# A change to a kernel

A Trainium2 kernel in Tile. Each change is traced through the code before it is run; then its result is given, and at the end why.

## The inputs

From the reference program:

~~~python
D_MODEL = 2048
BATCH = 1
SEQ = 256
DEPTH = 2
ATTN_WIDTH = D_MODEL // 2
DIFF_HEAD_DIM = 64
DIFF_HEADS = ATTN_WIDTH // (2 * DIFF_HEAD_DIM)
S5_WIDTH = D_MODEL // 2
S5_GROUP = 16
S5_GROUPS = S5_WIDTH // S5_GROUP
S5_STATE = 64
IN_WIDTH = 3 * ATTN_WIDTH + S5_WIDTH
MIX_WIDTH = ATTN_WIDTH + S5_WIDTH
Q_BLOCK = 128
RWKV_HEAD = 64
RWKV_HEADS = D_MODEL // RWKV_HEAD
DECAY_LORA = 96
AAA_LORA = 96
GATE_LORA = 256
D_FF = -(-8 * D_MODEL // (3 * 256)) * 256
N_EVEN = (DEPTH + 1) // 2
N_ODD = DEPTH // 2
RMS_EPS = 1e-6
GN_EPS = 64e-5
F32 = jnp.float32
kernel_name = "hybrid_diffattn_s5_rwkv7_sandwich"
~~~

The reference program's inputs, by name, type and shape:

~~~text
x: float32 [1, 256, 2048]
norm_gains: float32 [2, 4, 2048]
ev_w_in: float32 [1, 2048, 4096]
ev_lambda_qk: float32 [1, 4, 64]
ev_attn_subln: float32 [1, 128]
ev_s5_lambda_re: float32 [1, 64, 64]
ev_s5_lambda_im: float32 [1, 64, 64]
ev_s5_log_dt: float32 [1, 64]
ev_s5_b_re: float32 [1, 64, 64, 16]
ev_s5_b_im: float32 [1, 64, 64, 16]
ev_s5_c_re: float32 [1, 64, 16, 64]
ev_s5_c_im: float32 [1, 64, 16, 64]
ev_s5_d: float32 [1, 64, 16]
ev_s5_w_glu: float32 [1, 1024, 1024]
ev_w_out: float32 [1, 2048, 2048]
od_mu: float32 [1, 6, 2048]
od_w_r: float32 [1, 2048, 2048]
od_w_k: float32 [1, 2048, 2048]
od_w_v: float32 [1, 2048, 2048]
od_w0: float32 [1, 2048]
od_w1: float32 [1, 2048, 96]
od_w2: float32 [1, 96, 2048]
od_a0: float32 [1, 2048]
od_a1: float32 [1, 2048, 96]
od_a2: float32 [1, 96, 2048]
od_g1: float32 [1, 2048, 256]
od_g2: float32 [1, 256, 2048]
od_k_k: float32 [1, 2048]
od_k_a: float32 [1, 2048]
od_r_k: float32 [1, 32, 64]
od_ln_w: float32 [1, 2048]
od_ln_b: float32 [1, 2048]
od_w_o: float32 [1, 2048, 2048]
ffn_w_gate: float32 [2, 2048, 5632]
ffn_w_up: float32 [2, 2048, 5632]
ffn_w_down: float32 [2, 5632, 2048]
~~~

## The kernel

This version passes the check below. Parts that the changes do not touch are left out, as marked.

~~~python
import math
from contextlib import ExitStack, contextmanager
import numpy as np
import concourse.bass as bass
import concourse.tile as tile
from concourse import mybir
F32 = mybir.dt.float32
F32R = mybir.dt.float32r
BF16 = mybir.dt.bfloat16
I32 = mybir.dt.int32
AF = mybir.ActivationFunctionType
ALU = mybir.AluOpType
PSUM = bass.MemoryType.PSUM
DRAM = bass.MemoryType.DRAM
P = 128
T = 256
DM = 2048
KD = DM // P
DFF = 5632
KF = DFF // P
CB = 8
NBLK = 6208
GP = 4
NG = 16 // GP
C = 64
NC_ = T // C
LC = 32
HP = 1000
S5P = 1000
ATP = 3000
MID = 3000
# ... lines 32 to 38 stand in the diff
S2 = 6
FE = 24
FI = 20
LAG = 2
LX = ((0, 2), (0, 0), (2, 2), (1, 0), (4, 4), (2, 0), (8, 4), (12, 4))
W0 = 54
XP = 20000
SET = 0
OH = 5
F1, F2, F3 = 5, 7, 9
NW = DM // 512
NF = DFF // 512
LATE = 4
W1, W2, W3, W4 = 8, 55, 16, 20
TR = 6
PINNED = (mybir.EngineType.Activation, mybir.EngineType.DVE, mybir.EngineType.Pool)
MP = ((1, 4, 7, 10, 13), (1, 4, 7, 10, 13), (1, 4, 7, 10, 13))
NR = 7
BE = "a"
NB = 1
GE = 'kr'
PG = 'r'
GW = True
SP = (1, 2, 3)
L0, LI, LS, LO, LA0, LA1, LA2, LA3 = 78, 6, 28, 4, 2, 28, 8, 15
SEQ = (("v", 0), ("q", 0), ("u", 4), ("u", 5), ("q", 1), ("q", 2), ("u", 6), ("u", 7), ("q", 3), ("q", 4), ("v", 1),
       ("q", 5), ("q", 6), ("q", 7))
def _cols(v):
    v = np.asarray(v, np.float32).reshape(-1)
    return np.ascontiguousarray(v.reshape(-1, P).T)
def _const_global(i):
    ident = np.eye(P, dtype=np.float32)
    ones = np.ones((P, P), np.float32)
    gains = np.concatenate([_cols(i["norm_gains"][l, j]) for l in range(2) for j in range(4)], 1)
    return [("ident", ident), ("ones", ones), ("gains", gains)]
def _pairs(v):
    return np.ascontiguousarray(np.asarray(v, np.float32).reshape(32, P).T)
def _const_even(i):
    q = np.arange(P)[:, None]
    k = np.arange(T)[None, :]
    d = (P + q - k).astype(np.float32)
    dist = np.where(d >= 0, d, np.float32(1e30)).astype(np.float32)
    lq = np.broadcast_to(np.asarray(i["ev_lambda_qk"][0], np.float32).reshape(1, -1), (P, 256))
    ldt = np.repeat(np.asarray(i["ev_s5_log_dt"][0], np.float32), 64)
    return [
        ("dist", dist),
        ("lq", lq),
        ("subln", np.asarray(i["ev_attn_subln"][0], np.float32).reshape(P, 1)),
        ("s5d", _cols(i["ev_s5_d"][0])),
        ("lre", _pairs(i["ev_s5_lambda_re"][0])),
        ("lim", _pairs(i["ev_s5_lambda_im"][0])),
        ("ldt", _pairs(ldt)),
    ]
def _const_odd(i):
    s = np.arange(64)[:, None]
    t = np.arange(64)[None, :]
    m = np.concatenate([(s < t), (s <= t)], 1).astype(np.float32)
    reset = np.ones((P, T), np.float32)
    reset[:, ::C] = 0.0
    ind = np.kron(np.eye(2, dtype=np.float32), np.ones((64, 1), np.float32))
    out = [("mask", np.concatenate([m, m], 0)), ("reset", reset), ("ind", ind),
           ("mh", np.full((P, 2 * GP), -0.5, np.float32))]
    for n in ("w0", "a0", "k_k", "k_a", "r_k"):
        out.append((n, _cols(i["od_" + n][0])))
    return out
def _ln_rows(i):
    r = np.stack([np.asarray(i["od_" + n][0], np.float32) for n in ("ln_w", "ln_b")])
    return np.ascontiguousarray(np.broadcast_to(r, (P, 2, DM)))
def _const_rows(i):
    r = np.asarray(i["norm_gains"], np.float32)
    r = np.concatenate([r[l, j] for l in range(2) for j in (1, 2, 3)])[None]
    return [("rows", np.ascontiguousarray(np.broadcast_to(r, (P, r.shape[1]))))]
def _const_x(i):
    x = np.asarray(i["x"][0], np.float32)
    return [("x", np.ascontiguousarray(x.reshape(2, P, DM).transpose(1, 0, 2).reshape(P, 2 * DM)))]
def _const_mix(i):
    return [("mu", np.concatenate([_cols(i["od_mu"][0, j]) for j in range(6)], 1))]
CONST_SETS = {"cg": _const_global, "ce": _const_even, "co": _const_odd, "cm": _const_mix, "cr": _const_rows, "cx": _const_x}
def _layout(fn, i):
    parts = fn(i)
# ... lines 119 to 170 left out
class Prog:
# ... lines 172 to 260 left out
    def unpin(self):
        traced = self.nc.cur_bb.bb.instructions
        start = next(k for k in reversed(range(len(traced))) if traced[k] is self.mark) + 1
# ... lines 264 to 326 left out
    def n_outer(self, w, m, zH, zL=None, ks=None, ps=None, mid=None):
        self.lab(w + str(m // 4))
        ps = self.pg() if ps is None else ps
        ks = list(ks if ks is not None else range(len(zH)))
        for a, k in enumerate(ks):
            self.mmb(ps, w, k, m, zH[k], zL and zL[k], a == 0, a == len(ks) - 1)
            if mid and a == len(ks) * 3 // 4:
                mid()
        return ps[:, :T]
    def tile(self, w, m, zH, zL, ks=None):
        self.lab(w + str(m // 4))
        ps = self.pg()
        ks = list(ks if ks is not None else range(len(zH)))
# ... lines 340 to 455 left out
    def wide(self, w, n, zH, zL, ks, pss, nb=4, hook=None, first=True, last=True):
        ks = list(ks)
# ... lines 458 to 490 left out
    def seam(self, out, R, part=None, x=None):
        def post(t, i, ps):
# ... lines 493 to 496 left out
            if t and i == NW - 1:
                traced = self.nc.cur_bb.bb.instructions
                self.late.append(traced[next(k for k in reversed(range(len(traced))) if traced[k] is end) + 1:])
# ... lines 500 to 667 left out
    def mid(self):
        return self.tc.high_priority(offset=MID)
    def even(self):
        nc, v, gp = self.nc, self.nc.vector, self.nc.gpsimd
        with self.phase("ev"):
# ... lines 673 to 695 left out
            for k in range(KD):
                us = next(steps)
# ... lines 698 to 804 left out
            for d in main():
                n += d
                for side in sides:
                    while side[0] <= n:
                        side[0] = n + next(side[1], 1e9)
# ... lines 810 to 991 left out
    def attn(self, ce, lam, h, q, k, vt, oH, oL, st):
# ... lines 993 to 1030 left out
        po = self.pb()
        self.mm(po[:, :P], pts[:, :P], vt[:, 0])
        self.mm(po[:, P:T], pts[:, P:T], vt[:, 0], True, False)
        self.mm(po[:, P:T], pts[:, T:], vt[:, 1], False, True)
# ... lines 1035 to 1037 left out
        for s in range(2):
            nc.scalar.activation(on[:, s * P:s * P + P], po[:, s * P:s * P + P], AF.Square, accum_out=ms[:, s:s + 1])
        v.tensor_scalar(mse, ms, 1.0 / 128, 1e-5, op0=ALU.mult, op1=ALU.add)
        nc.gpsimd.tensor_tensor(r2, mse, self.mhalf, op=ALU.pow)
        for s in range(2):
            nc.scalar.activation(on[:, s * P:s * P + P], po[:, s * P:s * P + P], AF.Copy, scale=r2[:, s:s + 1])
# ... lines 1044 to 1183 left out
    def rwkv(self, x, macc):
# ... lines 1185 to 1187 left out
        with self.phase("od") as po:
            with self.phase("odb"):
                xs = [self.dram([P, DM]) for _ in range(2)]
                co = {}
                vv = self.rwkv_keys(co, po, xs, x, m)
            with self.phase("odc"):
                self.alias = {"gr": "ft", "j": "T"}
                macc = self.rwkv_values(co, po, vv)
# ... lines 1196 to 1210 left out
        co.update(w0h=w0h, a0h=a0h, hka=hka, oka=oka, pc=pc)
# ... lines 1212 to 1226 left out
    def rwkv_keys(self, co, po, xs, x, m):
# ... lines 1228 to 1245 left out
        def mixes(j):
            HL = self.arr("MX", 8, 16, F32R, po), self.arr("MX", 8, 16, F32R, po)
# ... lines 1248 to 1250 left out
        mx = lambda: self.arr("MX", 8, 16, F32, po)
        rr = self.arr("MX", 8, 16, F32R, po), self.arr("MX", 8, 16, F32R, po)
# ... lines 1253 to 1274 left out
                    v.scalar_tensor_tensor(ts[i], h[k + i], mu1[:, k + i:k + i + 1], ts[i], op0=ALU.mult, op1=ALU.add)
                r = [self.split(rr[0][k + i], rr[1][k + i], ts[i], lag=True) for i in range(2)]
            return lambda: [a() for a in r]
        self.strict = True
        self.due()
        R0, R1 = self.rest()
        norm(0, 0, v)
        turn(0, 0)
        c = len(self.order) // CB
        norm(1, 0, v)
        turn(1, 0)
        self.warm(W4)
        norm(0, 1)
        a = mix2(0)
        norm(1, 1)
        a()
        b = mix2(2)
        b()
        self.fetch(c + 1)
        rs = None
        for q in range(4):
            for k in range(4 * q, 4 * q + 4):
                if k == 4 * q + 1 and q < 3:
                    for t in range(2):
                        turn(t, q + 1)
                    if q < 2:
                        for t in range(2):
                            norm(t, q + 2)
                    a = mix2(4 * q + 4)
                    a()
                    b = mix2(4 * q + 6)
                    b()
                    if q == 0:
                        self.unpin()
                rs = next(steps)
        self.strict = False
        for t in range(2):
            nc.sync.dma_start(xs[t][:], x[t])
        Rd = [self.dram([P, T])[:] for _ in range(16)]
        def evac_r(j, ps):
            t = self.tmp("KR")
            with self.hi():
                nc.scalar.copy(t, ps)
            nc.sync.dma_start(Rd[j], t)
        for j in range(NR):
            evac_r(j, rs[j])
        hid = self.xslots(F32R)
        for n, w, j in ((2, "g1", 5), (1, "a1", 4), (0, "w1", 1)):
            H = mx()
            for k in range(KD):
                mix1(j, k, H[k], k in MP[n])
            for i in range(2 if n == 2 else 1):
                ps = self.n_outer(w, i, H)
                t = self.tmp("m")
                if n == 2:
                    nc.scalar.activation(t, ps, AF.Tanh, scale=0.5)
                    v.tensor_scalar(t, t, 0.5, 0.5, op0=ALU.mult, op1=ALU.add)
                elif n == 0:
                    nc.scalar.activation(t, ps, AF.Tanh)
                self.split(hid[:, n + i], hid[:, 4 + n + i], ps if n == 1 else t)
        self.rwkv_consts(co)
        co["bd"] = [self.slot(f"bd{i}", 1, shape=[P, NC_, 2, C]) for i in range(NB)]
        for t in co["bd"]:
            for i in range(2):
                gp.memset(t[64 * i:64 * i + 64, :, 1 - i], 0.0)
        for j in range(NR, 16):
            if j == KM:
                kk = mixes(2)
            evac_r(j, self.n_outer("wr", j, *rr))
        Vs = self.xslots(shape=[P, 2, 2, 512])
        for j in range(16):
            if j % 2 == 0:
                gw = [(w, k, m) for m in (j, j + 1) for w, k in (("w2", 0), ("a2", 0), ("g2", 0), ("g2", 1))]
                gw = [self.block(*a, pool=GW) for a in gw]
                E = self.slot("H", 4, shape=[P, 2, NC_, 2, 2, C])
                E = [self.gates(co, hid, j + i, Rd[j + i], gw[4 * i:], E[:, i]) for i in range(2)]
            with self.tc.high_priority(offset=PM):
                self.pair(co, kk, j, E[j % 2])
            if j == VM:
                vv = mixes(3)
# ... lines 1355 to 1370 stand in the diff
        g, p = j // GP, j % GP
        col = lambda n: co[n][:, j:j + 1]
        ch = lambda a: a.rearrange("p (c s) -> p c s", c=NC_)
        self.lab(f"gates{j}")
        r = self.tmp("r")
        nc.sync.dma_start(r, Rd)
        ps = self.pb()
        lora = lambda o, w, i, a, b: (self.mm(o, w[0], hid[:, i], a, False), self.mm(o, w[0], hid[:, 4 + i], False, False),
                                      self.mm(o, w[1], hid[:, i], False, b))
        lora(ps[:, :T], gw[0], 0, True, True)
        lora(ps[:, T:], gw[1], 1, True, True)
        ld, ta, Pv, iv = (self.tmp("m") for _ in range(4))
        with self.hi():
            nc.scalar.activation(ld, ps[:, :T], AF.Tanh, scale=0.5, bias=col("w0h"))
            nc.scalar.activation(ta, ps[:, T:], AF.Tanh, scale=0.5, bias=col("a0h"))
        e = -math.exp(-0.5) / 2
        nc.scalar.activation(ld, ld, AF.Identity, bias=1.0)
        v.tensor_tensor_scan(ld, co["reset"], ld, 0.0, op0=ALU.mult, op1=ALU.add)
        nc.scalar.activation(Pv, ld, AF.Exp, scale=e)
        nc.scalar.activation(iv, ld, AF.Exp, scale=-e)
        gp.memset(E[:, :, 0, 0, 0:1], 1.0)
        nc.scalar.activation(E[:, :, 0, 0, 1:], ch(ld)[:, :, :C - 1], AF.Exp, scale=e)
        nc.scalar.copy(co["pc"][:, j].unsqueeze(2), ch(Pv)[:, :, C - 1:C])
        kf = self.tmp("m")
        nc.scalar.activation(kf, ta, AF.Identity, scale=col("hka"), bias=col("oka"))
        v.scalar_tensor_tensor(E[:, :, 1, 0], ch(ta), 1.0, ch(iv), op0=ALU.add, op1=ALU.mult)
        (gp if "k" in GE else v).tensor_tensor(E[:, :, 1, 1], ch(kf), ch(iv), op=ALU.mult)
        rk = self.tmp("rk")
        v.scalar_tensor_tensor(rk, r, col("r_k"), kf, op0=ALU.mult, op1=ALU.mult)
        (gp if "r" in GE else v).tensor_tensor(E[:, :, 0, 1], ch(r), ch(Pv), op=ALU.mult)
        ps = self.pb()
        for i in range(2):
            lora(ps[:, :T], gw[2 + i], 2 + i, i == 0, i == 1)
        t = self.tmp("m")
        with self.hi():
            nc.scalar.copy(t, ps[:, :T])
        nc.sync.dma_start(co["G"][g][:, p], t)
        return E, rk
    def pair(self, co, kk, j, E):
        nc, v = self.nc, self.nc.vector
        g, p, hf, j8 = j // GP, j % GP, j // 8, j % 8
        col = lambda n: co[n][:, j:j + 1]
        ch = lambda a: a.rearrange("p (c s) -> p c s", c=NC_)
        E, rk = E
        ps = self.n_outer("wk", j, *kk)
        self.lab(f"pair{j}")
        k = self.tmp("KR")
        with self.hi():
            nc.scalar.copy(k, ps)
        sq = self.tmp("m")
        nc.scalar.activation(sq, k, AF.Square, scale=col("k_k"))
        for i in range(2):
            o = E[:, :, i, 0]
            v.scalar_tensor_tensor(o, ch(k), col("nhk" if i else "k_k"), o, op0=ALU.mult, op1=ALU.mult)
        (nc.gpsimd if "k" in PG else v).tensor_tensor(E[:, :, 1, 1], ch(k), E[:, :, 1, 1], op=ALU.mult)
        (nc.gpsimd if "r" in PG else v).tensor_tensor(rk, rk, k, op=ALU.mult)
        nc.sync.dma_start(co["CH"][g][:, :, :, p].rearrange("p c a b t -> p (c a) (b t)"),
                          E.rearrange("p c a b t -> p (c a) (b t)"))
        ps = self.pa()
        for c_ in range(NC_):
            self.mm(ps[0:C, c_:2 * NC_:NC_], sq[:, c_ * C:(c_ + 1) * C], co["ind"])
        for t_ in range(2):
            self.mm(ps[:, 8 + 2 * t_:10 + 2 * t_], rk[:, t_ * P:(t_ + 1) * P], co["ind"])
        d = co["d"][0:C, hf, j8 * 8:j8 * 8 + 8]
        v.tensor_scalar(d, ps[0:C, 0:8], 1e-24, None, op0=ALU.max)
        v.reciprocal(d, d)
        v.tensor_copy(co["bon"][:, j].rearrange("p t h -> p (t h)"), ps[:, 8:12])
        ak = self.tmp("ak", [P, 2, NC_, C])
        bd = co["bd"][j % len(co["bd"])]
        for h in range(2):
            hr = slice(64 * h, 64 * h + 64)
            if BE == "a":
                nc.scalar.copy(bd[hr, :, h], E[hr, :, 0, 0])
            else:
                nc.gpsimd.tensor_copy(bd[hr, :, h], E[hr, :, 0, 0])
        ps = self.pa().rearrange("p (c h t) -> p c h t", c=NC_, h=2)
        for c_ in range(NC_):
            self.mm(ps[:, c_], E[:, c_, 1].rearrange("p b t -> p (b t)"), bd[:, c_].rearrange("p h t -> p (h t)"))
        v.tensor_tensor(ak, ps.rearrange("p c h t -> p h c t"),
                        co["mask"][:, :C].unsqueeze(1).unsqueeze(1).to_broadcast([P, 2, NC_, C]), op=ALU.mult)
        nc.sync.dma_start(co["AK"][hf][:, j8 * 8:j8 * 8 + 8], ak.rearrange("p h c t -> p (h c) t"))
    def inverse(self, co, po, hf):
        self.lab(f"inv{hf}")
        nc, v = self.nc, self.nc.vector
        AK, Tf = co["AK"][hf], co["Tf"][hf]
        tile_ = lambda: self.slot("XI", 2, shape=[P, 1024], pool=po)
        B = 32
        X, XT = tile_(), tile_()
        Xv, XTv = (a.rearrange("p (a b) -> p a b", b=B) for a in (X, XT))
        ps = self.pb()
        d = co["d"][0:C, hf]
        for b in range(2):
            self.mm(ps[64 * b:64 * b + 64, :64], d, self.ident[:64, :64])
            nc.sync.dma_start(Xv[64 * b:64 * b + 64], AK[B * b:B * b + B, :, B * b:B * b + B].rearrange("s i t -> i s t"))
        dl = self.slot("dl", 2, shape=[P, B], pool=po)
        for b in range(2):
            nc.scalar.copy(dl[64 * b:64 * b + 64], ps[64 * b:64 * b + 64, B * b:B * b + B])
        v.tensor_tensor(Xv, Xv, dl.unsqueeze(2).to_broadcast([P, B, B]), op=ALU.mult)
        for s in range(1, B - 1):
            n = B - 1 - s
            a = Xv[:, 0:s, s:s + 1].to_broadcast([P, s, n])
            b = Xv[:, s:s + 1, s + 1:].to_broadcast([P, s, n])
            w = XTv[:, 0:s, 0:n]
            v.tensor_tensor(w, a, b, op=ALU.mult)
            v.tensor_tensor(Xv[:, 0:s, s + 1:], Xv[:, 0:s, s + 1:], w, op=ALU.add)
        v.memset(X[:, 0:1024:B + 1], 1.0)
        for b in range(2):
            nc.sync.dma_start(Tf[B * b:B * b + B, :, B * b:B * b + B].rearrange("s i t -> i s t"), Xv[64 * b:64 * b + 64])
        v.tensor_tensor(XTv[:64], Xv[:64].rearrange("p a b -> p b a"),
                        dl[:64].unsqueeze(2).to_broadcast([64, B, B]), op=ALU.mult)
        Td = self.dram([64, 1024])
        nc.sync.dma_start(Td[:], XT[:64])
        return Td
    def inverse2(self, co, po, hf, Td):
        self.lab(f"invb{hf}")
        nc = self.nc
        AK, Tf = co["AK"][hf], co["Tf"][hf]
        B = 32
        A, W = (self.slot("XI", 2, shape=[P, 2, 16, B], pool=po) for _ in range(2))
        for q in range(4):
            r, i = slice(B * q, B * q + B), slice(16 * q, 16 * q + 16)
            nc.sync.dma_start(A[r, 0], AK[0:B, i, B:2 * B])
            nc.sync.dma_start(A[r, 1], Td[i].rearrange("i (t s) -> t i s", s=B))
            nc.sync.dma_start(W[r, 0], Tf[B:2 * B, i, B:2 * B])
        yield
        self.lab(f"invb{hf}")
        ps = self.pb()
        for i in range(16):
            for q in range(4):
                r = slice(B * q, B * q + B)
                self.mm(ps[r, i * B:(i + 1) * B], A[r, 0, i], A[r, 1, i])
        nc.scalar.copy(W[:, 1].rearrange("p a b -> p (a b)"), ps)
        yield
        self.lab(f"invb{hf}")
        ps = self.pb()
        for i in range(16):
            for q in range(4):
                r = slice(B * q, B * q + B)
                self.mm(ps[r, i * B:(i + 1) * B], W[r, 1, i], W[r, 0, i])
        nc.scalar.copy(A[:, 0].rearrange("p a b -> p (a b)"), ps)
        for q in range(4):
            r, i = slice(B * q, B * q + B), slice(16 * q, 16 * q + 16)
            nc.sync.dma_start(Tf[0:B, i, B:2 * B], A[r, 0])
    def values(self, vv, g, V, w="wv", col=None, wait=None, st=None):
        zH, zL = vv
        pss = [self.pg(), self.pg()]
        for k in range(KD):
            h, l = self.blocks(w, k, GP * g)
            for t in range(2):
                self.lab(f"{w}{g}")
                ts = slice(t * P, t * P + P)
                self.mm(pss[t], zH[k][:, ts], h, k == 0, False)
                self.mm(pss[t], zH[k][:, ts], l, False, False)
                self.mm(pss[t], zL[k][:, ts], h, False, k == KD - 1)
                yield 2
        if wait:
            yield from wait()
            st["v"] = V = self.slot("V", 1, shape=[P, 2, 512])
            st["vn"] += 1
        with self.hi():
            if col is not None:
                for t in range(2):
                    self.nc.scalar.activation(V[:, t], pss[t], AF.Copy, scale=col[:, t:t + 1])
            else:
                self.nc.scalar.copy(V[:, 0], pss[0])
                self.nc.vector.tensor_copy(V[:, 1], pss[1])
    def rwkv_values(self, co, po, vv):
        nc, v, gp = self.nc, self.nc.vector, self.nc.gpsimd
        vv, Vs = vv
        oT = []
        for n in ("QB", "VB"):
            co[n] = [self.slot(n + str(i), 1, shape=[P, GP, 2, C]) for i in range(2)]
            for t in co[n]:
                for h in range(2):
                    gp.memset(t[64 * h:64 * h + 64, :, 1 - h], 0.0)
        part = self.halves([self.xslots(), self.mslots()])
        V = [Vs[:, g % 2] for g in range(NG)]
        def work():
            for w, g in FILL:
                if w == "v":
                    yield from self.values(vv, g, V[g])
                    have.append(g)
                else:
                    while done[0] < 2 * g + 2:
                        yield 0
                    yield from self.wo(oT, g, part)
        fills, owed, have, done = work(), [0.0], [0], [0]
        def fill(n):
            owed[0] += n
            while owed[0] > 0:
                d = next(fills, 0)
                if not d:
# ... lines 1563 to 1583 stand in the diff
            while c == NC_ - 1 and g + 1 < NG and g + 1 not in have:
                fill(1)
            nxt = self.chunk(co, g, c, cur, nxt, fill, i2)
            if late and late[0][0] <= s - LAG:
                end()
            if c % 2:
                with self.mid():
                    late.append((s, self.finish(co, g, c // 2, Y, V[g], cur) + (oT[g],)))
            cur = nxt
        fill(FE)
        while late:
            end()
        fill(1000)
        out = Prog.Out(self, [self.halves([self.mslots()])[0], part[1]], 1, 1)
        self.run(self.wo(oT, NG - 1, part, out))
        self.warm(W1)
        self.strict = False
        return out
    def wo(self, oT, g, part, out=None):
        zH, zL = ({g * GP + p: oT[g][:, a + p] for p in range(GP)} for a in (0, GP))
        ks = range(g * GP, g * GP + GP)
        for n in range(NW - 1 if out else NW):
            pss, cs = [self.pg(), self.pg()], slice(n * 512, n * 512 + 512)
            yield from self.wide("wo", 4 * n, zH, zL, ks, pss)
            if out:
                out.add(pss, n, part)
                continue
            with self.hi():
                for t in range(2):
                    if g == 0:
                        self.nc.scalar.copy(part[t][:, cs], pss[t])
                    else:
                        self.nc.vector.tensor_tensor(part[t][:, cs], pss[t], part[t][:, cs], op=ALU.add)
        if out:
            steps = []
            for n in range(NW - 1, NW):
                out.ready(n)
                pss = [self.pg(), self.pb()]
                steps += [(k, 4 * n, pss, k == ks[0], k == ks[-1]) for k in ks]
            self.R0 = []
            yield from self.skew("wo", zH, zL, steps,
                                 post=self.seam(out, lambda t: self.R0.append(out.R(t)),
                                                lambda t, i: [(0, part[t][:, 512 * i:512 * i + 512])]))
    def chunk_in(self, co, g, c, Vs):
        self.lab(f"pre{g}")
        nc, v = self.nc, self.nc.vector
        hf, NH, x0 = g // 2, 2 * GP, (g % 2) * 2 * GP
        hr = [slice(0, 64), slice(64, 128)]
        ix = lambda a: a.rearrange("p (x c) t -> p x c t", c=NC_)
        Tt = self.tmp("T", [C, NH, C])
        nc.sync.dma_start(Tt, ix(co["Tf"][hf])[:, x0:x0 + NH, c])
        CH = self.tmp("CH", [P, 2, GP, 2, C])
        nc.sync.dma_start(CH, co["CH"][g][:, c])
        QB, VB = co["QB"][(g * NC_ + c) % 2], co["VB"][(g * NC_ + c) % 2]
        MV = self.tmp("MV", [P, GP, 2, C])
        e = 64 * (c % 2)
        vs = Vs[g][e:e + 64, c // 2].rearrange("p (j h i) -> p j h i", h=2, i=C)
        ak = ix(co["AK"][hf])[64:P, x0:x0 + NH, c].rearrange("t (j h) s -> t j h s", h=2)
        for h in range(2):
            nc.sync.dma_start(QB[hr[h], :, h], co["CH"][g][hr[h], c, 0, :, 1])
            nc.sync.dma_start(MV[hr[h], :, 0], ak[:, :, h])
            nc.scalar.copy(VB[hr[h], :, h], vs[:, :, h])
        ps = self.pa()
        for p in range(GP):
            self.mm(ps[:, p * P:(p + 1) * P], CH[:, 1, p].rearrange("p b t -> p (b t)"), QB[:, p].rearrange("p h t -> p (h t)"))
        MU = self.tmp("MU", [C, GP, 2, C])
        pv = ps.rearrange("p (j h t) -> p j h t", h=2, t=C)
        mask = lambda r: co["mask"][r, C:].unsqueeze(1)
        v.tensor_tensor(MU.rearrange("p j h t -> p (j h) t"), ps[0:C].rearrange("p (x t) -> p x t", t=C),
                        mask(hr[0]).to_broadcast([C, NH, C]), op=ALU.mult)
        for h in range(2):
            v.tensor_tensor(MV[hr[h], :, 1], pv[64:P, :, h], mask(hr[1]).to_broadcast([C, GP, C]), op=ALU.mult)
        uv = self.tmp("uv", [P, 512])
        nc.scalar.copy(uv[64:P], Vs[g][e:e + 64, c // 2])
        tk = None
        if c < NC_ - 1:
            tk = self.tmp("tk", [P, 512])
            ps = self.pa()
            for p in range(GP):
                self.pe(nc.tensor.transpose(ps[:, p * P:(p + 1) * P], CH[:, 1, p].rearrange("p b t -> p (b t)"), self.ident))
# ... lines 1664 to 1672 left out
    def chunk(self, co, g, c, I, nxt, fill, i2):
# ... lines 1674 to 1679 left out
        with self.mid():
# ... lines 1681 to 1690 left out
            if i2:
                next(i2)
        fill(F1)
        with self.mid():
# ... lines 1695 to 1700 left out
            if i2:
                next(i2)
        fill(F2)
        with self.mid():
# ... lines 1705 to 1722 left out
            if i2:
                next(i2, None)
            nxt = nxt() if nxt else None
        fill(F3)
# ... lines 1727 to 1810 left out
~~~

## The check

Each version is built for the chip and then run in the instruction-level simulator with its race detector on. The run must end, and the outputs must be finite and agree with the reference within bounds. A version can fail by a data race, a semaphore race, a deadlock, NaN or inf, wrong values, a read of memory that it has not written, or a refusal by the build. The simulator fills memory that was never written with NaN and refuses most reads of bytes that still belong to an earlier tile. Tile gives a tile its slot at its first write; tiles of one tag take their slots in the order in which the code first writes them, while other ready work may be reordered; a deadlock over slots is found when the kernel is built.

## Change 1, to the kernel above

~~~diff
--- before.py
+++ after.py
@@ -32,7 +32,6 @@
 KM = 11
 PM = 0
 I0 = 8
-I1 = 16
 VM = 6
 FILL = (("v", 1), ("v", 2), ("v", 3), ("o", 0), ("o", 1), ("o", 2))
 STRICT = True
@@ -1355,16 +1354,10 @@
             if j == I0:
                 with self.mid():
                     iv = self.inverse(co, po, 0)
-            if j == I1:
-                with self.mid():
-                    list(self.inverse2(co, po, 0, iv))
-        if I1 > 15:
-            with self.mid():
-                list(self.inverse2(co, po, 0, iv))
         for _ in self.values(vv, 0, Vs[:, 0]):
             pass
         with self.mid():
-            co["iv"] = self.inverse(co, po, 1)
+            co["iv"] = [iv, self.inverse(co, po, 1)]
         return vv, Vs
     def gates(self, co, hid, j, Rd, gw, E):
         nc, v, gp = self.nc, self.nc.vector, self.nc.gpsimd
@@ -1563,21 +1556,29 @@
                     break
                 owed[0] -= d
         self.strict = STRICT
+        i2 = self.inverse2(co, po, 0, co["iv"][0])
         with self.mid():
+            next(i2)
+        fill(FI // 2)
+        with self.mid():
+            next(i2)
             cur = self.chunk_in(co, 0, 0, V)
+        fill(FI // 4)
+        with self.mid():
+            list(i2)
         late = []
         def end():
             with self.mid():
                 self.finish2(co, *late.pop(0)[1])
             done[0] += 1
-        fill(FI)
+        fill(FI // 4)
         for s in range(NG * NC_):
             g, c = s // NC_, s % NC_
             if c == 0:
                 oT.append(self.slot("MX", 8, F32R, pool=po))
             cur["Y"] = self.tmp("Y", [P, 512]) if c % 2 == 0 else Y
             Y = cur["Y"]
-            i2 = self.inverse2(co, po, 1, co["iv"]) if s == S2 else None
+            i2 = self.inverse2(co, po, 1, co["iv"][1]) if s == S2 else None
             nxt = None
             if s + 1 < NG * NC_:
                 nxt = lambda: self.chunk_in(co, (s + 1) // NC_, (s + 1) % NC_, V)
~~~

### Trace

1. Hunks in order.
 - Constant `I1` is removed.
 - In the keys phase, both `inverse2(co, po, 0, iv)` calls go. `co["iv"]` becomes a list of `iv` and the result of `inverse(co, po, 1)`.
 - In `rwkv_values`, a generator `i2` for half 0 is created and advanced in three places. `chunk_in(co, 0, 0, V)` now sits after its second advance, and `fill(FI)` becomes 10, 5 and 5.
 - The loop's `i2` for half 1 now takes `co["iv"][1]`.
 - Touched: tag `XI`, the `pb` PSUM tiles, `AK[0]`, `Tf[0]` and two `Td` buffers.

2. Names. Does any use of `I1` survive? The printed uses were the two removed tests. `iv` is bound at `j == I0` (8), inside the loop `range(16)`, that is 0..15, so it exists when the list is built. `co["iv"][0]` and `co["iv"][1]` are the `Td` DRAM tensors that `inverse` returns, and `inverse2` reads `Td[i]`. The types match.

3. Tag `XI`. `inverse` takes X and XT; `inverse2` takes A and W, also 4 KiB per partition (2*16*32*4 bytes). The old order was inverse(0), inverse2(0), inverse(1), inverse2(1). The new order is inverse(0), inverse(1), inverse2(0), inverse2(1). Does anything of half 0 need its X after inverse(1) takes the slots? `inverse` ends with `nc.sync.dma_start(Td[:], XT[:64])` and with X sent to `Tf`; `inverse2` reloads from `AK`, `Td` and `Tf`. No earlier XI tile is read again, so the rotation has no cycle on these lines.

4. Half 1. `S2` is 6, so `i2` is advanced three times inside chunk s = 6: two plain `next(i2)` and one `next(i2, None)`. Its last DMA is therefore traced in chunk 6. Half 1 is first read by `chunk_in` for s = 8 (g = 2, hf = 1), which is called within chunk 7. The write comes first.

5. Half 0, generator stages. Before its first `yield`, `inverse2` loads A and W. Between the first and second `yield`, it does the first product and the copy to `W[:, 1]`. After the second `yield` come the second product, the copy to `A[:, 0]`, and `nc.sync.dma_start(Tf[0:B, i, B:2 * B], A[r, 0])`. The first `next(i2)` runs stage one and the second runs stage two. Stage three runs only in `list(i2)`.

6. Is `chunk_in` deferred? Its result is used as `cur["Y"] = ...`, so it is an ordinary call that returns a mapping, not a generator. It traces at once `nc.sync.dma_start(Tt, ix(co["Tf"][hf])[:, x0:x0 + NH, c])`. With g = 0 and c = 0: hf = 0, x0 = 0, NH = 8. The read covers partitions 0..63 and columns 0..63 of entries i = 0, 4, ..., 28.

7. Overlap with stage three. For q = 0 the late write covers i = 0..15, for q = 1 i = 16..31, always rows 0..31 and columns 32..63. Every one of the eight entries read contains such a block. The read is traced after stage two and before stage three.

8. Could the scheduler still place the write first? Tile orders accesses by traced program order, so this pair is a write after a read and the DMA into `Tf` is held behind the read. No race arises: the read always gets the older bytes. The old code traced all of `inverse2(0)` in the keys phase, ahead of `chunk_in`; that ordering is what was removed.

9. What are the older bytes? `Tf` is viewed as `"s i t -> i s t"` in DMAs. The Trainium skill says an SBUF side of a DMA takes its partition from dim 0 only, so such a view fits DRAM, and `Tf` is taken as DRAM. `inverse` writes only the two diagonal blocks `[B*b:B*b+B, :, B*b:B*b+B]`. The upper right block has one printed writer, stage three. The lower left block must be filled by a line not printed; whether that line also clears the upper right one cannot be seen. On the printed lines the block is unwritten, and the simulator holds NaN there. If it was zeroed, the values are finite and the inverse lacks its off-diagonal block.

10. Later trips. `chunk_in` for s = 1 (c = 1) is called inside chunk 0, after `list(i2)`, so it reads a complete `Tf[0]`. s = 7 is similar, and s = 15 uses half 1. Only g = 0, c = 0 is wrong, but it covers eight heads, and a chunk's state feeds the later chunks. The lines that consume `Tt` are left out.

11. Remaining place: fills. `fill(FI // 2)` runs before `late` and `end` are bound, but `work` uses only `have`, `done`, `oT`, `part` and `V`, all set earlier. The sum 10 + 5 + 5 equals `FI` = 20. Nothing further follows from this.

12. Weighing. The stale read of `Tf[0]` is certain on every schedule, and steps 2, 3, 4 and 11 show nothing met earlier. A pass would need the upper right block not to matter, yet it is computed for this read. On the printed writers, the load of `Tt` reads NaN, so NaN is the forecast. Wrong finite values are the close alternative if an unprinted line zeroes all of `Tf`, and an unwritten-read report is another name for the same read.

Verdict before the run: it produces NaN or inf (chance of passing: 4 in 100).

### Result

The version produced NaN or inf.

~~~text
NonfiniteError: dr1189_11631 has 8192 nan elements, 25%
~~~

## Why change 1 failed

Another version passed the same check. Against the failing version:

~~~diff
--- before.py
+++ after.py
@@ -1562,16 +1562,17 @@
         fill(FI // 2)
         with self.mid():
             next(i2)
-            cur = self.chunk_in(co, 0, 0, V)
         fill(FI // 4)
         with self.mid():
             list(i2)
+        fill(FI // 4)
+        with self.mid():
+            cur = self.chunk_in(co, 0, 0, V)
         late = []
         def end():
             with self.mid():
                 self.finish2(co, *late.pop(0)[1])
             done[0] += 1
-        fill(FI // 4)
         for s in range(NG * NC_):
             g, c = s // NC_, s % NC_
             if c == 0:
~~~

The rule comes from the code: all of `Tf[0]` must be written before `chunk_in` loads it, and an order that follows the trace cannot supply a write traced later.

The failing version calls `chunk_in(co, 0, 0, V)` straight after the second `next(i2)`. Only `list(i2)` then runs the last stage of `inverse2`, whose `nc.sync.dma_start(Tf[0:B, i, B:2 * B], A[r, 0])` is the one printed writer of the upper right 32 x 32 blocks. So `Tt`, loaded from `co["Tf"][hf]`, takes those blocks unwritten.

The arithmetic fits: `Tt` has 64 x 8 x 64 = 32768 elements, and eight blocks of 32 x 32 are 8192, exactly 25%. The message names `dr1189_11631`, not `Tt`: that is likely `Tf[0]`, which the load of `Tt` reads, and the count matches that read exactly.

The repair moves `cur = self.chunk_in(co, 0, 0, V)` below `list(i2)`, which cures the order. The kernel before change 1 was protected because `list(self.inverse2(co, po, 0, iv))` ran in the keys phase.

On a chip (not run) the load would bring whatever old bytes lie in those blocks, so the first chunk would be wrong there too, not necessarily NaN.

The trace in hindsight. Steps 5 to 7 decided it: stage three, which writes rows 0..31 and columns 32..63, is traced after the load of the eight entries 0, 4, ..., 28.

Step 11 is false where it says `work` "uses only `have`, `done`, `oT`, `part` and `V`"; it also uses `vv` and `FILL`. Both are set earlier, so its conclusion stands.

Step 9 rested on unprinted lines for the lower left block and inferred that `Tf` is DRAM. The result settles its main doubt: 8192 is one block per entry, so the upper right block was never cleared and the lower left one held finite values. The place of `Tf` stays an inference.

To carry over. When a staged generator is spread among other work, find which stage writes each block of its result, and check that every consumer is traced after the stage that writes the last block it reads.
